# A change to a kernel

A Trainium2 kernel in Tile for eight cores. Each change is traced through the code before it is run; then its result is given, and at the end why.

## The inputs

From the reference program:

~~~python
D_MODEL = 1024
BATCH = 1
SEQ = 1024
DEPTH = 1
SB_HEADS = 16
SB_HEAD_DIM = 64
SB_WIDTH = SB_HEADS * SB_HEAD_DIM
SB_BLOCK = 128
GLA_HEADS = 4
GLA_KEY_WIDTH = D_MODEL // 2
GLA_VALUE_WIDTH = D_MODEL
GLA_DK = GLA_KEY_WIDTH // GLA_HEADS
GLA_DV = GLA_VALUE_WIDTH // GLA_HEADS
GLA_GATE_RANK = 16
GLA_GATE_TAU = 16.0
GLA_CHUNK = 64
D_FF = -(-8 * D_MODEL // (3 * 256)) * 256
RMS_EPS = 1e-6
IN_SIZES = (SB_WIDTH, SB_WIDTH, SB_WIDTH,
            GLA_KEY_WIDTH, GLA_KEY_WIDTH, GLA_VALUE_WIDTH, GLA_VALUE_WIDTH, GLA_GATE_RANK,
            D_MODEL, D_MODEL)
IN_WIDTH = sum(IN_SIZES)
kernel_name = "hybrid_stickbreak_gla_gated_block"
_drawn_inputs = setup_float32
def setup_float32(seed: int = 0) -> dict:
    key = jax.random.key(0)
    ks = jax.random.split(key, 16)
    f32 = jnp.float32
    nrm = lambda k, shape, fan_in: jax.random.normal(k, shape, f32) * (fan_in ** -0.5)
    gain = lambda k, shape: 1.0 + 0.02 * jax.random.normal(k, shape, f32)
    return {
        "x": jax.random.normal(ks[0], (BATCH, SEQ, D_MODEL), f32),
        "norm1_g": gain(ks[1], (DEPTH, D_MODEL)),
        "w_in": nrm(ks[2], (DEPTH, D_MODEL, IN_WIDTH), D_MODEL),
        "sb_q_norm_g": gain(ks[3], (DEPTH, SB_HEAD_DIM)),
        "sb_k_norm_g": gain(ks[4], (DEPTH, SB_HEAD_DIM)),
        "gla_gate_w2": nrm(ks[5], (DEPTH, GLA_GATE_RANK, GLA_KEY_WIDTH), GLA_GATE_RANK),
        "gla_gate_b": 0.1 * jax.random.normal(ks[6], (DEPTH, GLA_KEY_WIDTH), f32),
        "gla_out_norm_g": gain(ks[7], (DEPTH, GLA_DV)),
        "w_branch_sb": nrm(ks[8], (DEPTH, SB_WIDTH, D_MODEL), SB_WIDTH),
        "w_branch_gla": nrm(ks[9], (DEPTH, GLA_VALUE_WIDTH, D_MODEL), GLA_VALUE_WIDTH),
        "w_out": nrm(ks[10], (DEPTH, D_MODEL, D_MODEL), D_MODEL),
        "norm2_g": gain(ks[11], (DEPTH, D_MODEL)),
        "w_ffn_gate": nrm(ks[12], (DEPTH, D_MODEL, D_FF), D_MODEL),
        "w_ffn_up": nrm(ks[13], (DEPTH, D_MODEL, D_FF), D_MODEL),
        "w_ffn_down": nrm(ks[14], (DEPTH, D_FF, D_MODEL), D_FF),
    }
def setup_float32(seed=0):
    import zlib
    import numpy as np
    out = dict(_drawn_inputs(seed))
    spreads = {}
    factors = {'norm1_g': 3.243,
     'sb_q_norm_g': 22.578,
     'sb_k_norm_g': 29.11,
     'gla_gate_b': 3.792,
     'gla_out_norm_g': 8.0,
     'norm2_g': 11.349}
    for name, (base, spread) in spreads.items():
        noise = np.random.default_rng([zlib.crc32(name.encode()), seed]).standard_normal(out[name].shape)
        drawn = base * np.exp(spread * noise) if base else spread * noise
        out[name] = __import__('jax').numpy.asarray(drawn.astype(out[name].dtype))
    for name, factor in factors.items():
        out[name] = (out[name] * factor).astype(out[name].dtype)
    return out
def setup_inputs():
    return {k: jnp.asarray(v).astype(jnp.bfloat16) for k, v in setup_float32(0).items()}
~~~

## The kernel

This version passes the check below.

~~~python
from contextlib import ExitStack
import concourse.bass as bass
from concourse import mybir
F32 = mybir.dt.float32
BF = mybir.dt.bfloat16
FP = mybir.dt.float16
AF = mybir.ActivationFunctionType
ALU = mybir.AluOpType
AX = mybir.AxisListType
GROUPS = [list(range(8))]
EPS = 1e-6
SB0 = 14336
OT = SB0 + 4 * 4096 + 3 * 2080 + 4 * 2048
HT = OT + 2048
CW = HT + 16384
SL = [CW + 18688 + 16384 * j for j in range(3)]
XS = SL[2] + 16384
ON_ACT = ()
def input_shard_spec():
    four = ("core_a", "core_b")
    return {"gla_gate_w2": (None, None, four), "gla_gate_b": (None, four)}
def kernel(tc, ins, outs):
    nc = tc.nc
    out = outs[0]
    x = ins["x"][0]
    w_in = ins["w_in"][0].rearrange("(ko p) n -> p ko n", p=128)
    w_bsb = ins["w_branch_sb"][0].rearrange("(ko p) n -> p ko n", p=128)
    w_bgla = ins["w_branch_gla"][0].rearrange("(ko p) n -> p ko n", p=128)
    w_out = ins["w_out"][0].rearrange("(ko p) n -> p ko n", p=128)
    w_gate = ins["w_ffn_gate"][0].rearrange("(ko p) n -> p ko n", p=128)
    w_up = ins["w_ffn_up"][0].rearrange("(ko p) n -> p ko n", p=128)
    w_down = ins["w_ffn_down"][0].rearrange("(ko p) n -> p ko n", p=128)
    es = ExitStack()
    with es:
        pers = es.enter_context(tc.sbuf_pool(name="pers", bufs=1))
        big = es.enter_context(tc.sbuf_pool(name="big", bufs=1))
        KB = 1024
        ps = es.enter_context(tc.psum_pool(name="ps", bufs=1))
        idle = [0]
        def fill(t, lhsT, rhs=None):
            n, idle[0] = idle[0], 0
            for _ in range(n):
                if rhs is None:
                    tr(t[:, 0, :], lhsT[:], lhsT[:])
                else:
                    mm(t[:, 0:128], lhsT=lhsT[:], rhs=rhs[:], start=True, stop=True)
            return t
        def mm_ps():
            return fill(ps.tile([128, 512], F32, name="mm", tag="mm", bufs=3), bones, bones)
        def z_ps():
            return fill(ps.tile([128, 512], F32, name="z", tag="z", bufs=2), bones, bones)
        def tr_ps(dt):
            return fill(ps.tile([128, 8, 128], dt, name="tr", tag="tr", bufs=2), ident_f if dt == FP else ident_b)
        def o_ps():
            return fill(ps.tile([128, 512], F32, name="ops", tag="ops", bufs=1), bones, bones)
        ph1 = ExitStack()
        p1 = ph1.enter_context(tc.sbuf_pool(name="p1", bufs=1))
        def after(inst, prev):
            tc.add_manual_dep(inst.ins, prev.ins.name,
                              mybir.DependencyInfo(mybir.DependencyClass.NoSync, mybir.DependencyReason.DATA),
                              reason="act tables")
        last = {}
        def pinned(key, inst):
            if key in last:
                after(inst, last[key])
            last[key] = inst
            return inst
        def mm(*a, **k):
            return pinned("pe", nc.tensor.matmul(*a, **k))
        def tr(*a):
            return pinned("pe", nc.tensor.transpose(*a))
        def act(**k):
            return pinned("act", nc.scalar.activation(**k))
        def dve(what, **k):
            return pinned("dve", getattr(nc.vector, what)(**k))
        def pool(what, **k):
            return pinned("pool", getattr(nc.gpsimd, what)(**k))
        pid_s = nc.sync.partition_id()
        pid_g = nc.gpsimd.partition_id()
        ident_f = pers.tile([128, 128], FP, name="ident_f")
        ident_b = pers.tile([128, 128], BF, name="ident_b")
        ident_w = pers.tile([128, 128], F32, name="ident_w")
        ones = pers.tile([128, 128], F32, name="ones")
        nc.vector.memset(ones[:], 1.0)
        for idt in (ident_f, ident_b, ident_w):
            nc.gpsimd.affine_select(out=idt[:], in_=ones[:], pattern=[[-1, 128]], compare_op=ALU.is_equal,
                                    fill=0.0, base=0, channel_multiplier=1)
        nhalf = pers.tile([128, 16], F32, name="nhalf")
        nc.vector.memset(nhalf[:], -0.5)
        epst = pers.tile([128, 1], F32, name="epst")
        nc.vector.memset(epst[:], EPS)
        onesb = pers.tile([128, 1], BF, name="onesb")
        nc.vector.memset(onesb[:], 1.0)
        bones = pers.tile([128, 128], BF, name="bones")
        nc.vector.memset(bones[:], 0.0)
        for h in range(2):
            nc.vector.memset(bones[64 * h:64 * h + 64, 64 * h:64 * h + 64], 1.0)
        dmask = pers.tile([128, 32], F32, name="dmask")
        for b in range(4):
            nc.gpsimd.affine_select(out=dmask[32 * b:32 * b + 32, :], in_=ones[32 * b:32 * b + 32, 0:32],
                                    pattern=[[1, 32]], compare_op=ALU.is_ge, fill=0.0, base=0,
                                    channel_multiplier=-1)
        idle[0] = 36
        z_ps()
        xts = []
        def load_x(b):
            xt = big.tile([128, 1024], BF, name="xt%d" % b, offset=(0 if b < 4 else SL[2]) + 2 * (b % 4) * KB)
            nc.sync.dma_start(out=xt[:], in_=x[b * 128:(b + 1) * 128, :])
            xts.append(xt)
        w_row = big.tile([128, 8, 400], BF, name="w_row", offset=CW)
        w_t = [big.tile([128, 8, 128], BF, name="w_t%d" % j, offset=CW + 6400 + 2048 * j if j < 4 else 2048 * j) for j in range(6)]
        def col(dst, off):
            nc.sync.dma_start(out=dst, in_=w_in[:, :, bass.ds(off, 128)])
        load_x(0)
        g1 = pers.tile([128, 8], BF, name="g1")
        nc.scalar.dma_start(out=g1[:], in_=ins["norm1_g"][0].rearrange("(ko p) -> p ko", p=128))
        hd = pid_s // 2
        w_sk, w_sq, w_gk, w_gq, w_gs, w_gg = w_t
        load_x(1)
        col(w_row[:, :, 0:128], pid_s * 128 + 4096)
        nc.sync.dma_start(out=w_row[:, :, 128:144], in_=w_in[:, :, 6144:6160])
        load_x(2)
        load_x(3)
        col(w_row[:, :, 144:272], pid_s * 128 + 5120)
        load_x(4)
        col(w_row[:, :, 272:400], pid_s * 128 + 2048)
        for b in range(5, 8):
            load_x(b)
        col(w_sk[:], pid_s * 128 + 1024)
        col(w_sq[:], pid_s * 128)
        w2 = pers.tile([16, 128], BF, name="w2")
        nc.sync.dma_start(out=w2[:], in_=ins["gla_gate_w2"][0])
        gb = pers.tile([128, 1], BF, name="gb")
        nc.sync.dma_start(out=gb[:], in_=ins["gla_gate_b"][0].rearrange("(p o) -> p o", o=1))
        gqk = pers.tile([128, 2], BF, name="gqk")
        for j, nm in enumerate(("sb_q_norm_g", "sb_k_norm_g")):
            for h in range(2):
                nc.sync.dma_start(out=gqk[64 * h:64 * h + 64, j:j + 1],
                                    in_=ins[nm][0].rearrange("(p o) -> p o", o=1))
        gout = pers.tile([128, 128], BF, name="gout")
        half = pid_s % 2
        nc.sync.dma_start(out=gout[:], in_=ins["gla_out_norm_g"][0][bass.ds(half * 128, 128)].unsqueeze(0)
                            .to_broadcast([128, 128]))
        rmask = p1.tile([128, 4, 128], BF, name="rmask")
        nc.gpsimd.memset(rmask[:], 1.0)
        nc.gpsimd.memset(rmask[:, :, 0:1], 0.0)
        S = [p1.tile([128, 4, 128], BF, name="S%d" % hf) for hf in range(2)]
        for t in S:
            nc.gpsimd.memset(t[:], 0.0)
        ngb = pers.tile([128, 1], F32, name="ngb")
        gsc = pers.tile([128, 1], F32, name="gsc")
        g2 = pers.tile([128, 8], BF, name="g2")
        xo = pers.tile([128, 1024], BF, name="xo")
        col(w_gk[:], hd * 128 + 3584)
        col(w_gq[:], hd * 128 + 3072)
        nc.sync.dma_start(out=g2[:], in_=ins["norm2_g"][0].rearrange("(ko p) -> p ko", p=128))
        nc.sync.dma_start(out=xo[:], in_=x[bass.ds(pid_s * 128, 128), :])
        def rsqrt_mean(dst, ssum, n, w):
            nc.vector.tensor_scalar(out=dst, in0=ssum, scalar1=1.0 / n, scalar2=EPS, op0=ALU.mult, op1=ALU.add)
            nc.gpsimd.tensor_tensor(out=dst, in0=dst, in1=nhalf[:, 0:w], op=ALU.pow)
        hT = [big.tile([128, 8, 512], FP, name="hT%d" % hf, offset=HT + 8192 * hf) for hf in range(2)]
        osend = p1.tile([128, 8, 130], BF, name="osend")
        gsend = p1.tile([128, 8, 256], BF, name="gsend")
        og = pers.tile([128, 8, 130], BF, name="og")
        gall = pers.tile([128, 8, 256], BF, name="gall")
        oall = pers.tile([128, 8, 128], FP, name="oall")
        ss8 = pers.tile([128, 8], F32, name="ss8")
        oT = big.tile([128, 8, 128], FP, name="oT", offset=OT)
        cs = [big.tile([128, 4, 128], F32, name="cs%d" % hf, offset=XS + 12288 + 2048 * hf) for hf in range(2)]
        sqT = [p1.tile([128, 4, 128], FP, name="sqT%d" % hf) for hf in range(2)]
        skT = [p1.tile([128, 4, 128], FP, name="skT%d" % hf) for hf in range(2)]
        rks = [[p1.tile([128, 4, 2], F32, name="r%d%d" % (hf, j)) for j in range(2)] for hf in range(2)]
        dec = [p1.tile([128, 4, 1], F32, name="dec%d" % hf) for hf in range(2)]
        E = [{nm: p1.tile([128, 4, 128], BF, name="%s%d" % (nm, hf)) for nm in ("k128", "k64", "kD", "qD", "qi", "kl")}
             for hf in range(2)]
        sq4 = pers.tile([128, 4], F32, name="sq4")
        rg = pers.tile([128, 4], F32, name="rg")
        D = {}
        st = {}
        state = [None]
        count = {}
        steps = {}
        def step(*names):
            def reg(fn):
                for nm in names:
                    steps[nm[0]] = (fn, nm[1:])
                return fn
            return reg
        def slot(key, n):
            count[key] = count.get(key, -1) + 1
            return count[key] % n
        flat = lambda t: t[:].rearrange("p a b -> p (a b)")
        def blkview(t, blk):
            return flat(t).rearrange("p (n l) -> p n l", l=blk)
        def dtile():
            return big.tile([128, 4, 128], F32, name="d", offset=XS + 2048 * slot("d", 4))
        def mean(dst, ssum, n):
            dve("tensor_scalar", out=dst, in0=ssum, scalar1=1.0 / n, scalar2=EPS, op0=ALU.mult, op1=ALU.add)
        def rsqrt(dst, w):
            pool("tensor_tensor", out=dst, in0=dst, in1=nhalf[:, 0:w], op=ALU.pow)
        def t_proj(w, hf):
            pp = mm_ps()
            for ko in range(8):
                mm(pp[:], lhsT=w[:, ko, :], rhs=hT[hf][:, ko, :], start=ko == 0, stop=ko == 7)
            return pp
        blocks = range(8)
        halves = range(2)
        pairs = [(f, j) for f in range(2) for j in range(2)]
        @step(*[("sq%d" % b, b) for b in blocks])
        def _(b):
            junk = big.tile([128, 1024], BF, name="junk", offset=12 * KB)
            D["ss", b] = p1.tile([128, 1], F32, name="ss", tag="ss", bufs=8)
            act(out=junk[:], in_=xts[b][:], func=AF.Square, accum_out=D["ss", b][:])
        @step(*[("rs%d" % b, b) for b in blocks])
        def _(b):
            D["rs", b] = p1.tile([128, 1], F32, name="rs", tag="rs", bufs=8)
            mean(D["rs", b][:], D["ss", b][:], 1024)
        @step(*[("pw%d" % b, b) for b in blocks])
        def _(b):
            rsqrt(D["rs", b][:], 1)
        @step(*[("xn%d" % b, b) for b in blocks])
        def _(b):
            D["xn", b] = big.tile([128, 1024], FP, name="xn", offset=(8 + 2 * slot("xn", 2)) * KB)
            dve("tensor_scalar", out=D["xn", b][:], in0=xts[b][:], scalar1=D["rs", b][:], scalar2=None, op0=ALU.mult)
        @step(*[("T%d" % b, b) for b in blocks])
        def _(b):
            tp = D["T", b] = tr_ps(FP)
            for ko in range(8):
                tr(tp[:, ko, :], D["xn", b][:, ko * 128:(ko + 1) * 128], ident_f[:])
            D["nT"] = D.get("nT", 0) + 1
            if D["nT"] == 8:
                col(w_gg[:], pid_s * 128 + 7184)
                col(w_gs[:], pid_s * 128 + 6160)
        @step(*[("ht%d" % b, b) for b in blocks])
        def _(b):
            if b in ON_ACT:
                if b == ON_ACT[0]:
                    D["g1f"] = pers.tile([128, 8], F32, name="g1f")
                    dve("tensor_copy", out=D["g1f"][:], in_=g1[:])
                for ko in range(8):
                    act(out=hT[b // 4][:, ko, b % 4 * 128:b % 4 * 128 + 128], in_=D["T", b][:, ko, :], func=AF.Copy,
                        scale=D["g1f"][:, ko:ko + 1])
                return
            dve("tensor_tensor", out=hT[b // 4][:, :, b % 4 * 128:b % 4 * 128 + 128], in0=D["T", b][:],
                in1=g1[:].unsqueeze(2).to_broadcast([128, 8, 128]), op=ALU.mult)
        @step(*[("A%d" % b, b, 0) for b in blocks], *[("R%d" % b, b, 1) for b in blocks])
        def _(b, j):
            pp = D["rows", b, j] = mm_ps()
            c0, c1 = ((0, 144), (144, 400))[j]
            for ko in range(8):
                mm(pp[:, 0:c1 - c0], lhsT=hT[b // 4][:, ko, b % 4 * 128:b % 4 * 128 + 128], rhs=w_row[:, ko, c0:c1],
                   start=ko == 0, stop=ko == 7)
        @step(*[("ga%d" % b, b) for b in blocks])
        def _(b):
            D["gv", b] = p1.tile([128, 144], BF, name="gvlr", tag="gvlr", bufs=8)
            act(out=D["gv", b][:], in_=D["rows", b, 0][:, 0:144], func=AF.Copy)
        @step(*[("gb%d" % b, b) for b in blocks])
        def _(b):
            D["rv", b] = p1.tile([128, 256], FP, name="rsv", tag="rsv", bufs=8)
            act(out=D["rv", b][:], in_=D["rows", b, 1][:, 0:256], func=AF.Copy)
        @step(*[("lr%d" % f, f) for f in halves])
        def _(f):
            tp = D["lr", f] = tr_ps(BF)
            for b in range(4):
                tr(tp[0:16, b, :], D["gv", 4 * f + b][:, 128:144], ident_b[:])
        @step(*[("lre%d" % f, f) for f in halves])
        def _(f):
            D["lrT", f] = p1.tile([16, 4, 128], BF, name="lrT", tag="lrT", bufs=1)
            act(out=D["lrT", f][:], in_=D["lr", f][0:16, 0:4, :], func=AF.Copy)
        @step(*[("cum%d" % f, f) for f in halves])
        def _(f):
            D["cum", f] = mm_ps()
            mm(D["cum", f][:], lhsT=w2[:], rhs=D["lrT", f][:], start=True, stop=True)
        @step(*[("sp%d" % f, f) for f in halves])
        def _(f):
            if f == D.setdefault("first sp", f):
                dve("tensor_scalar", out=ngb[:], in0=gb[:], scalar1=-1.0, scalar2=None, op0=ALU.mult)
            D["sp", f] = dtile()
            act(out=flat(D["sp", f]), in_=D["cum", f][:], func=AF.Softplus, scale=-1.0, bias=ngb[:])
        @step(*[("cs%d" % f, f) for f in halves])
        def _(f):
            dve("tensor_tensor_scan", out=flat(cs[f]), data0=flat(rmask), data1=flat(D["sp", f]), initial=0.0,
                op0=ALU.mult, op1=ALU.add)
        @step(*[("d%s%d" % (c, f), c, f) for c in "ABCD" for f in halves])
        def _(c, f):
            blk, pos = {"A": (128, 63), "B": (64, 31), "C": (32, 15), "D": (128, 127)}[c]
            d = D["d", c, f] = dtile()
            v = blkview(cs[f], blk)
            (pool if c == "A" else dve)("tensor_tensor", out=blkview(d, blk), in0=v,
                                        in1=v[:, :, pos:pos + 1].to_broadcast([128, 512 // blk, blk]),
                                        op=ALU.subtract)
            if c == "C":
                dve("tensor_scalar", out=flat(d), in0=flat(d), scalar1=1280.0, scalar2=-1280.0, op0=ALU.min,
                    op1=ALU.max)
        def expo(out_, in_, sc):
            act(out=out_, in_=in_, func=AF.Exp, scale=sc)
        @step(*[("e%s%d" % (c, f), c, f) for c in "ABCDq" for f in halves])
        def _(c, f):
            e = E[f]
            if c == "q":
                expo(e["qi"][:], cs[f][:], -1.0 / 16)
                expo(dec[f][:], cs[f][:, :, 127:128], -1.0 / 16)
                return
            d = D["d", c, f]
            if c == "C":
                expo(e["kD"][:], d[:], 1.0 / 16)
                expo(e["qD"][:], d[:], -1.0 / 16)
            elif c == "D":
                expo(e["kl"][:], d[:], 1.0 / 16)
            else:
                blk = 128 if c == "A" else 64
                h = blk // 2
                ev, dv = blkview(e["k%d" % blk], blk), blkview(d, blk)
                expo(ev[:, :, 0:h], dv[:, :, 0:h], 1.0 / 16)
                expo(ev[:, :, h:blk], dv[:, :, h:blk], -1.0 / 16)
        @step(*[("SP%d%d" % p, *p) for p in pairs])
        def _(f, j):
            D["SP", f, j] = t_proj((w_sk, w_sq)[j], f)
        @step(*[("sk%d%d" % p, *p) for p in pairs])
        def _(f, j):
            D["sq", f, j] = p1.tile([128, 512], BF, name="sqk", tag="sqk", bufs=2)
            act(out=D["sq", f, j][:], in_=D["SP", f, j][:], func=AF.Square)
        @step(*[("ev%d%d" % p, *p) for p in pairs])
        def _(f, j):
            if j == 1:
                dve("tensor_copy", out=flat(sqT[f]), in_=D["SP", f, j][:])
                return
            if f == D.setdefault("first ev", f):
                dve("tensor_tensor", out=gsc[:], in0=gqk[:, 0:1], in1=gqk[:, 1:2], op=ALU.mult)
                dve("tensor_scalar", out=gsc[:], in0=gsc[:], scalar1=0.125, scalar2=None, op0=ALU.mult)
            D["kp", f] = big.tile([128, 4, 128], F32, name="kp%d" % f, offset=XS + 8192 + 2048 * f)
            dve("tensor_scalar", out=flat(D["kp", f]), in0=D["SP", f, j][:], scalar1=gsc[:], scalar2=None,
                op0=ALU.mult)
        @step(*[("sm%d%d" % p, *p) for p in pairs])
        def _(f, j):
            qs = D["sm", f, j] = o_ps()
            for b in range(4):
                mm(qs[:, 2 * b:2 * b + 2], lhsT=D["sq", f, j][:, b * 128:(b + 1) * 128],
                   rhs=bones[:, 0:128:64], start=True, stop=True)
        @step(*[("rr%d%d" % p, *p) for p in pairs])
        def _(f, j):
            mean(rks[f][j][:].rearrange("p a b -> p (a b)"), D["sm", f, j][:, 0:8], 64)
        @step(*[("pr%d%d" % p, *p) for p in pairs])
        def _(f, j):
            rv = rks[f][j][:].rearrange("p a b -> p (a b)")
            rsqrt(rv, 8)
            if j == 1:
                pool("tensor_scalar", out=rv, in0=rv, scalar1=-1.0, scalar2=None, op0=ALU.mult)
        @step(*[("rk%d" % f, f) for f in halves])
        def _(f):
            D["rk", f] = p1.tile([128, 4, 2, 64], FP, name="rkb", tag="rkb", bufs=1)
            pool("tensor_copy", out=D["rk", f][:], in_=rks[f][0][:].unsqueeze(3).to_broadcast([128, 4, 2, 64]))
        @step(*[("key%d" % f, f) for f in halves])
        def _(f):
            bc = D["bc", f] = mm_ps()
            for b in range(4):
                mm(bc[:, b * 128:(b + 1) * 128], lhsT=D["rk", f][:, b].rearrange("p h d -> p (h d)"),
                   rhs=ident_f[:], start=True, stop=True)
        @step(*[("kT%d" % f, f) for f in halves])
        def _(f):
            dve("tensor_tensor", out=flat(skT[f]), in0=flat(D["kp", f]), in1=D["bc", f][:], op=ALU.mult)
        @step(*[("gp%d%d" % p, *p) for p in pairs])
        def _(f, j):
            D["gp", f, j] = t_proj((w_gk, w_gq)[j], f)
        @step(*[("ge%d%d" % p, *p) for p in pairs])
        def _(f, j):
            t = D["g", f, j] = p1.tile([128, 4, 128], BF, name="gkq%d" % j, tag="gkq%d" % j, bufs=2)
            act(out=flat(t), in_=D["gp", f, j][:], func=AF.Copy, scale=(1.0, 128.0 ** -0.5)[j])
        @step(*[("pk%d" % f, f, 0) for f in halves], *[("pq%d" % f, f, 1) for f in halves])
        def _(f, j):
            src = D["g", f, j]
            for blk in (128, 64):
                h = blk // 2
                sl = (slice(0, h), slice(h, blk))[j]
                ev = blkview(E[f]["k%d" % blk], blk)[:, :, sl]
                dve("tensor_tensor", out=ev, in0=ev, in1=blkview(src, blk)[:, :, sl], op=ALU.mult)
            for nm in (("kD", "kl"), ("qD",))[j]:
                dve("tensor_tensor", out=E[f][nm][:], in0=E[f][nm][:], in1=src[:], op=ALU.mult)
        @step(*[("pi%d" % f, f) for f in halves])
        def _(f):
            pool("tensor_tensor", out=E[f]["qi"][:], in0=E[f]["qi"][:], in1=D["g", f, 1][:], op=ALU.mult)
        @step(*[("s64%d" % f, f) for f in halves])
        def _(f):
            s64, kq = mm_ps(), E[f]["k128"]
            D["s64", f] = s64
            for c in range(4):
                mm(s64[0:64, c * 64:(c + 1) * 64], lhsT=kq[:, c, 0:64], rhs=kq[:, c, 64:128], start=True, stop=True)
        @step(*[("e64%d" % f, f) for f in halves])
        def _(f):
            act(out=S[f][0:64, :, 64:128], in_=D["s64", f][0:64, 0:256].rearrange("p (c i) -> p c i", c=4),
                func=AF.Copy)
        @step(*[("s32%d" % f, f) for f in halves])
        def _(f):
            s32, kq = mm_ps(), E[f]["k64"]
            D["s32", f] = s32
            for c in range(4):
                for hh in range(2):
                    o0 = 64 * hh
                    mm(s32[o0:o0 + 32, c * 32:(c + 1) * 32], lhsT=kq[:, c, o0:o0 + 32],
                       rhs=kq[:, c, o0 + 32:o0 + 64], start=True, stop=True)
        @step(*[("e32%d" % f, f) for f in halves])
        def _(f):
            for hh in range(2):
                o0 = 64 * hh
                act(out=S[f][o0:o0 + 32, :, o0 + 32:o0 + 64],
                    in_=D["s32", f][o0:o0 + 32, 0:128].rearrange("p (c i) -> p c i", c=4), func=AF.Copy)
        @step(*[("sD%d" % f, f) for f in halves])
        def _(f):
            sD = D["sD", f] = mm_ps()
            for c in range(4):
                for b in range(4):
                    mm(sD[32 * b:32 * b + 32, c * 32:(c + 1) * 32], lhsT=E[f]["kD"][:, c, 32 * b:32 * b + 32],
                       rhs=E[f]["qD"][:, c, 32 * b:32 * b + 32], start=True, stop=True, tile_position=(0, 32 * b))
        @step(*[("eDD%d" % f, f) for f in halves])
        def _(f):
            for b in range(4):
                sl = slice(32 * b, 32 * b + 32)
                dve("tensor_tensor", out=S[f][sl, :, sl], in0=D["sD", f][sl, 0:128].rearrange("p (c i) -> p c i", c=4),
                    in1=dmask[sl].unsqueeze(1).to_broadcast([32, 4, 32]), op=ALU.mult)
        @step(*[("kl%d" % f, f) for f in halves])
        def _(f):
            tp = D["klp", f] = tr_ps(BF)
            for c in range(4):
                tr(tp[:, c, :], E[f]["kl"][:, c, :], ident_b[:])
        @step(*[("kle%d" % f, f) for f in halves])
        def _(f):
            D["klr", f] = p1.tile([128, 4, 128], BF, name="klr", tag="klr", bufs=2)
            act(out=D["klr", f][:], in_=D["klp", f][:, 0:4, :], func=AF.Copy)
        @step(*[("up%d" % f, f) for f in halves])
        def _(f):
            up = D["up", f] = mm_ps()
            for c in range(4 - f):
                mm(up[:, c * 128:(c + 1) * 128], lhsT=D["klr", f][:, c, :], rhs=D["gv", 4 * f + c][:, 0:128],
                   start=True, stop=True)
        @step(*[("us%d" % f, f) for f in halves])
        def _(f):
            D["us", f] = p1.tile([128, 4, 128], F32, name="us", tag="us", bufs=1)
            n = 4 - f
            act(out=D["us", f][:, 0:n, :], in_=D["up", f][:].rearrange("p (c i) -> p c i", c=4)[:, 0:n, :],
                func=AF.Copy)
        @step(*[("st%d%d" % (f, c), f, c) for f in halves for c in range(4 - f)])
        def _(f, c):
            cur = D["us", f][:, c, :]
            sb = p1.tile([128, 128], BF, name="stb", tag="stb", bufs=7)
            if state[0] is not None:
                t = p1.tile([128, 128], F32, name="state", tag="state", bufs=2)
                pool("tensor_scalar", out=t[:], in0=state[0], scalar1=dec[f][:, c, :], scalar2=None, op0=ALU.mult)
                pool("tensor_tensor", out=t[:], in0=t[:], in1=cur, op=ALU.add)
                cur = t[:]
            pool("tensor_copy", out=sb[:], in_=cur)
            st[4 * f + c] = sb
            state[0] = cur
        @step(*[("si%d" % f, f) for f in halves])
        def _(f):
            sr = D["sr", f] = p1.tile([128, 4, 128], BF, name="sr", tag="sr", bufs=2)
            for b in range(4):
                act(out=sr[:, b, :], in_=D["rv", 4 * f + b][:, 0:128], func=AF.Sigmoid)
        @step(*[("sma%d" % f, f, 0) for f in halves], *[("smb%d" % f, f, 2) for f in halves])
        def _(f, b0):
            sr = D["sr", f]
            for b in (b0, b0 + 1):
                pool("tensor_tensor", out=sr[:, b, :], in0=sr[:, b, :], in1=D["rv", 4 * f + b][:, 0:128], op=ALU.mult)
        @step(*[("smc%d" % f, f) for f in halves])
        def _(f):
            sr = D["sr", f]
            pool("tensor_tensor", out=sr[:], in0=sr[:], in1=gout[:].unsqueeze(1).to_broadcast([128, 4, 128]),
                 op=ALU.mult)
        @step(*[("out%d" % f, f) for f in halves])
        def _(f):
            op = D["out", f] = mm_ps()
            for c4 in range(4):
                c = 4 * f + c4
                dst = op[:, c4 * 128:(c4 + 1) * 128]
                mm(dst, lhsT=S[f][:, c4, :], rhs=D["gv", c][:, 0:128], start=True, stop=c == 0)
                if c > 0:
                    mm(dst, lhsT=E[f]["qi"][:, c4, :], rhs=st[c - 1][:], start=False, stop=True)
        @step(*[("oq%d" % f, f) for f in halves])
        def _(f):
            opv = D["out", f][:].rearrange("p (c i) -> p c i", c=4)
            for c4 in range(4):
                osq = p1.tile([128, 128], BF, name="osq", tag="osq", bufs=2)
                act(out=osq[:], in_=opv[:, c4, :], func=AF.Square, accum_out=ss8[:, 4 * f + c4:4 * f + c4 + 1])
            D["ob", f] = p1.tile([128, 4, 128], BF, name="ob", tag="ob", bufs=1)
            act(out=D["ob", f][:], in_=opv, func=AF.Copy)
        @step(*[("om%d" % f, f) for f in halves])
        def _(f):
            cl = slice(4 * f, 4 * f + 4)
            pool("tensor_tensor", out=osend[:, cl, 0:128], in0=D["ob", f][:], in1=D["sr", f][:], op=ALU.mult)
            pool("tensor_copy", out=osend[:, cl, 128], in_=ss8[:, cl])
            pool("tensor_tensor", out=osend[:, cl, 129], in0=ss8[:, cl], in1=osend[:, cl, 128], op=ALU.subtract)
        @step(*[("G%d%d" % p, *p) for p in pairs])
        def _(j, f):
            D["G", j, f] = t_proj((w_gg, w_gs)[j], f)
        @step(*[("Ge%d%d" % p, *p) for p in pairs])
        def _(j, f):
            act(out=gsend[:, 4 * f:4 * f + 4, 128 * j:128 * j + 128],
                in_=D["G", j, f][:].rearrange("p (c i) -> p c i", c=4), func=AF.Sigmoid)
        PO = SB0 + 4 * 4096
        TO = PO + 3 * 2080
        pieces = [(i, c) for i in blocks for c in range(1 + i // 4)]
        heads = [(i, h) for i in blocks for h in halves]
        @step(*[("z%d%d" % p, *p) for p in pieces])
        def _(i, c):
            if c == 0:
                for h in range(2):
                    D["nb", i, h] = big.tile([128, 1024], F32, name="nb", offset=SB0 + 4096 * slot("nb", 4))
            wc = min(512, 128 * (i + 1) - 512 * c)
            D["z", i, c] = zs = [z_ps(), z_ps()]
            for h in range(2):
                hp = slice(64 * h, 64 * h + 64)
                mm(zs[h][:, 0:wc], lhsT=sqT[i // 4][hp, i % 4, :], rhs=skT[c][hp, 0:wc // 128, :],
                   start=True, stop=True)
        @step(*[("g%d%d%d" % (i, c, h), i, c, h) for i, c in pieces for h in halves])
        def _(i, c, h):
            wc = min(512, 128 * (i + 1) - 512 * c)
            act(out=D["nb", i, h][:, 512 * c:512 * c + wc], in_=D["z", i, c][h][:, 0:wc], func=AF.Sigmoid,
                scale=rks[i // 4][1][:, i % 4, h:h + 1])
        @step(*[("mk%d%d" % p, *p) for p in heads])
        def _(i, h):
            W = 128 * (i + 1)
            nb = D["nb", i, h]
            pool("affine_select", out=nb[:, W - 128:W], in_=nb[:, W - 128:W], pattern=[[-1, 128]],
                 compare_op=ALU.is_gt, fill=1.0, base=0, channel_multiplier=1)
        @step(*[("sc%d%d" % p, *p) for p in heads])
        def _(i, h):
            W = 128 * (i + 1)
            P = D["P", i, h] = big.tile([128, 1025], FP, name="P", offset=PO + 2080 * slot("P", 3))
            pinned("dve", nc.vector.memset(P[:, W:W + 1], 1.0))
            rev = D["nb", i, h][:, 0:W][:, ::-1]
            dve("tensor_tensor_scan", out=P[:, 0:W][:, ::-1], data0=rev, data1=rev, initial=1.0,
                op0=ALU.mult, op1=ALU.min)
        @step(*[("su%d%d" % p, *p) for p in heads])
        def _(i, h):
            W = 128 * (i + 1)
            P = D["P", i, h]
            w = D["w", i, h] = big.tile([128, 1024], FP, name="w", offset=2048 * slot("w", 4))
            dve("tensor_tensor", out=w[:, 0:W], in0=P[:, 1:W + 1], in1=P[:, 0:W], op=ALU.subtract)
        @step(*[("B%d%d" % p, *p) for p in heads])
        def _(i, h):
            tp = D["B", i, h] = tr_ps(FP)
            for j in range(i + 1):
                tr(tp[:, j, :], D["w", i, h][:, j * 128:(j + 1) * 128], ident_f[:])
        @step(*[("we%d%d" % p, *p) for p in heads])
        def _(i, h):
            wT = D["wT", i, h] = big.tile([128, 8, 128], FP, name="wT", offset=TO + 2048 * slot("wT", 4))
            act(out=wT[:, 0:i + 1, :], in_=D["B", i, h][:, 0:i + 1, :], func=AF.Copy)
        @step(*[("C%d" % i, i) for i in blocks])
        def _(i):
            op = D["C", i] = o_ps()
            for j in range(i + 1):
                for h in range(2):
                    mm(op[64 * h:64 * h + 64, 0:128], lhsT=D["rv", j][:, 128 + 64 * h:192 + 64 * h],
                       rhs=D["wT", i, h][:, j, :], start=j == 0, stop=j == i)
        @step(*[("ce%d" % i, i) for i in blocks])
        def _(i):
            act(out=oT[:, i, :], in_=D["C", i][:, 0:128], func=AF.Copy)
        def load(ap, off, nk=8, nn=1024):
            t = big.tile([128, 8192], BF, name="wr", offset=off)
            v = t[:].rearrange("p (k n) -> p k n", k=nk)
            nc.sync.dma_start(out=v, in_=ap)
            return v
        def t_mm(wv, rhs, n):
            pp = mm_ps()
            for q in range(4):
                c0 = n * 512 + q * 128
                for ko in range(8):
                    mm(pp[:, q * 128:(q + 1) * 128], lhsT=wv[:, ko, c0:c0 + 128], rhs=rhs[:, ko, :],
                       start=ko == 0, stop=ko == 7)
            return pp, pp[:].rearrange("p (c i) -> p c i", c=4)
        @step(("q4",))
        def _():
            dve("tensor_reduce", out=sq4[:], in_=og[:, :, 128:130].rearrange("p (h a) c -> p h a c", a=2),
                axis=AX.XY, op=ALU.add)
            mean(rg[:], sq4[:], 256)
        @step(("pg",))
        def _():
            rsqrt(rg[:], 4)
        @step(("on",))
        def _():
            ogn = D["ogn"] = big.tile([128, 8, 128], BF, name="ogn", offset=8 * KB)
            for h in range(4):
                sl = slice(2 * h, 2 * h + 2)
                dve("tensor_scalar", out=ogn[:, sl, :], in0=og[:, sl, 0:128], scalar1=rg[:, h:h + 1], scalar2=None,
                    op0=ALU.mult)
        @step(("oT",))
        def _():
            tp = D["ogp"] = tr_ps(BF)
            for ko in range(8):
                tr(tp[:, ko, :], D["ogn"][:, ko, :], ident_b[:])
        @step(("oTe",))
        def _():
            D["ogT"] = big.tile([128, 8, 128], BF, name="ogT", offset=10 * KB)
            dve("tensor_copy", out=D["ogT"][:], in_=D["ogp"][:])
            D["t1"] = big.tile([128, 8, 128], BF, name="t1", offset=12 * KB)
        @step(("xt",))
        def _():
            tp = D["xt"] = tr_ps(BF)
            for ko in range(8):
                tr(tp[:, ko, :], xo[:, ko * 128:(ko + 1) * 128], ident_b[:])
        @step(("xte",))
        def _():
            xT = D["xT"] = big.tile([128, 8, 128], BF, name="xT", offset=CW + 16384)
            act(out=xT[:], in_=D["xt"][:], func=AF.Copy)
        @step(("bg0", 0), ("bg1", 1))
        def _(n):
            D["bg", n] = t_mm(wbg, D["ogT"], n)[1]
        @step(("t10", 0), ("t11", 1))
        def _(n):
            cl = slice(4 * n, 4 * n + 4)
            dve("tensor_tensor", out=D["t1"][:, cl, :], in0=D["bg", n], in1=gall[:, cl, 0:128], op=ALU.mult)
        ORDER = """
        sq0 rs0 sq1 pw0 xn0 rs1 pw1 W1 T0 xn1 ht0 W8 T1 sq2 ht1 W7 A0 sq3 rs2 ga0 pw2 W5 A1 rs3 pw3 xn2 ga1 sq4 xn3
        W6 T2 T3 ht2 R1 sq5 rs4 ht3 pw4 A2 R2 gb1 rs5 xn4 ga2 pw5 sq6 xn5 T4 sq7 A3 rs6 ht4 pw6 T5 gb2 SP00 ga3 xn6
        rs7 ht5 pw7 xn7 lr0 sk00 ev00 T6 lre0 sm00 A4 ht6 T7 ga4 A5 rr00 ht7 pr00 A6 ga5 cum0 ga6 A7 sp0 rk0 SP10
        ga7 cs0 lr1 sk10 gp11 dC0 dA0 lre1 ev10 dB0 sm10 cum1 ge11 rr10 SP11 pr10 sp1 eC0 cs1 gp00 ev11 sk11 dD0 eB0
        eD0 sm11 gp10 rr11 eq0 pr11 ge00 eA0 eq1 pk0 R7 dA1 ge10 pi1 dC1 key0 eA1 kl0 R4 gb7 kle0 kT0 rk1 eC1 dD1
        up0 z70 dB1 key1 us0 kT1 eB1 st00 st01 eD1 pq1 gb4 g700 pk1 xt xte W17 gp01 st02 st03 g701 s641 kl1 ge01 z71 kle1
        pq0 pi0 R3 g711 g710 s640 mk71 gb3 sc71 mk70 W3 z60 e640 e641 g600 W4 up1 sD0 R0 g601 us1 eDD0 z61 st10 gb0
        R6 g611 sc70 si0 SP01 st11 gb6 g610 su70 mk60 mk61 sc60 smb0 z50 sk01 s321 R5 st12 g500 e321 g501 sm01 ev01
        B70 sma0 gb5 z51 rr01 si1 su71 G11 smc0 su60 g511 g510 sc61 we70 sma1 B60 smb1 Ge11 B71 we60 su61 mk51 z40
        smc1 sc51 s320 we71 B61 sD1 G01 mk50 g401 pr01 g400 sc50 e320 we61 z41 out0 su50 Ge01 su51 C6 g410 g411 mk40
        eDD1 oq0 B50 mk41 z30 sc41 B51 out1 ce6 om0 g301 C7 sc40 g300 G10 ce7 we51 mk31 mk30 sc31 oq1 z20 su31 G00
        su40 g201 om1 su41 g200 sc30 Ge10 we50 mk21 X1 mk20 su30 W1 z10 Ge00 sc21 B40 g101 B30 C5 we40 mk11 sc20
        g100 Xg W2 B41 ce5 sc11 mk10 we30 z00 we41 q4 W4 B31 pg su21 g001 W3 C4 g000 su20 we31 sc10 B21 mk01 ce4
        mk00 su10 W1 B20 we21 sc01 C3 su01 B10 su11 we20 on ce3 W5 B01 we10 C2 we01 sc00 B11 oT ce2 su00 we11 B00 C1
        oTe we00 ce1 W5 C0 bg1 ce0 X2 bg0 t11 t10
        """.split()
        def run(names):
            for nm in names:
                if nm[0] == "W":
                    idle[0] = int(nm[1:])
                else:
                    fn, args = steps[nm]
                    fn(*args)
        run(ORDER[:34])
        wbg = load(w_bgla, SL[0])
        sends = {"X1": (og, osend), "Xg": (gall, gsend), "X2": (oall, oT)}
        at = sorted(ORDER.index(nm) for nm in sends)
        run(ORDER[34:at[0]])
        with tc.collective(replica_groups=GROUPS, shared_outs=[og[:], gall[:], oall[:]], sems=3) as cc:
            sems = dict(zip(sends, cc.sems))
            trigs = []
            for nm in ORDER[at[0]:at[2] + 1]:
                if nm in sends:
                    dst, src = sends[nm]
                    inc = cc.remote_dma_broadcast_einops(dst[:], src[:], remote_sem=sems[nm],
                                                         rearrange="R p S f -> S p R f")
                    trigs.append(cc.last_trigger)
                    cc.wait_inc(sems[nm], inc, acquire=[dst[:]])
                else:
                    run([nm])
        run(ORDER[at[2] + 1:])
        ph1.close()
        p2 = es.enter_context(tc.sbuf_pool(name="p2", bufs=1, reuse_waits="tile"))
        wbs = load(w_bsb, SL[1])
        wo = load(w_out, SL[2])
        t1 = D["t1"]
        xT = D["xT"]
        g2f = p2.tile([128, 8], F32, name="g2f")
        nc.vector.tensor_copy(out=g2f[:], in_=g2[:])
        xTg = p2.tile([128, 8, 128], BF, name="xTg")
        nc.vector.tensor_tensor(out=xTg[:], in0=xT[:], in1=g2[:].unsqueeze(2).to_broadcast([128, 8, 128]),
                                op=ALU.mult)
        def groups(pp, k, lhs, rhs, early):
            for k0, k1 in ((0, early), (early, 8)):
                for q in range(k):
                    for ko in range(k0, k1):
                        mm(pp[:, q * 128:(q + 1) * 128], lhsT=lhs(q, ko), rhs=rhs[:, ko, :],
                           start=(ko == 0 if early == 8 else q + ko == 0),
                           stop=(ko == 7 if early == 8 else q + ko == k + 6))
        SPLIT = [[(0, 2), (2, 4)], [(0, 2), (2, 3), (3, 4)]]
        mT = p2.tile([128, 8, 128], BF, name="mT")
        for c0, c1 in ((0, 4), (4, 6), (6, 7), (7, 8)):
            pp = mm_ps()
            cl, w = slice(c0, c1), c1 - c0
            for c in range(c0, c1):
                for ko in range(8):
                    mm(pp[:, (c - c0) * 128:(c - c0 + 1) * 128], lhsT=wbs[:, ko, c * 128:(c + 1) * 128],
                       rhs=oall[:, ko, :], start=ko == 0, stop=ko == 7)
            mt = p2.tile([128, 4, 128], F32, name="mt", tag="mt", bufs=2)
            nc.vector.tensor_tensor(out=mt[:, 0:w], in0=pp[:, 0:w * 128].rearrange("p (c i) -> p c i", c=w),
                                    in1=gall[:, cl, 128:256], op=ALU.mult)
            nc.vector.tensor_tensor(out=mT[:, cl, :], in0=mt[:, 0:w], in1=t1[:, cl, :], op=ALU.add)
        x2g = p2.tile([128, 8, 128], BF, name="x2g")
        x2h = p2.tile([128, 8, 128], FP, name="x2h")
        x2q = p2.tile([128, 8, 128], BF, name="x2q")
        for c0, c1 in ((0, 4), (4, 6), (6, 7), (7, 8)):
            pp = z_ps() if c0 == 6 else mm_ps()
            w = c1 - c0
            pv = pp[:, 0:w * 128].rearrange("p (c i) -> p c i", c=w)
            if c0 == 0:
                groups(pp, 4, lambda q, ko: wo[:, ko, q * 128:q * 128 + 128], mT, 6)
            for c in range(c0, c1):
                if c0:
                    for ko in range(8):
                        mm(pp[:, (c - c0) * 128:(c - c0 + 1) * 128], lhsT=wo[:, ko, c * 128:(c + 1) * 128],
                           rhs=mT[:, ko, :], start=ko == 0, stop=ko == 7)
            for c in range(c0, c1):
                nc.vector.scalar_tensor_tensor(out=x2g[:, c, :], in0=pv[:, c - c0, :], scalar=g2f[:, c:c + 1],
                                               in1=xTg[:, c, :], op0=ALU.mult, op1=ALU.add)
            cl = slice(c0, c1)
            x2 = p2.tile([128, 4, 128], F32, name="x2", tag="x2", bufs=2)
            nc.vector.tensor_tensor(out=x2[:, 0:w], in0=pv, in1=xT[:, cl, :], op=ALU.add)
            nc.scalar.activation(out=x2q[:, cl, :], in_=x2[:, 0:w], func=AF.Square)
            nc.gpsimd.tensor_copy(out=x2h[:, cl, :], in_=x2[:, 0:w])
        chunks = [(n * 512, 512) for n in range(5)] + [(2560, 256)]
        GU = [XS, CW, HT, HT - 16384, HT - 32768, XS]
        def row_rms():
            s2 = o_ps()
            for ko in range(8):
                mm(s2[:, 0:1], lhsT=x2q[:, ko, :], rhs=onesb[:], start=ko == 0, stop=ko == 7)
            rs2 = p2.tile([128, 1], F32, name="rs2")
            rsqrt_mean(rs2[:], s2[:, 0:1], 1024, 1)
            dg = p2.tile([128, 128], F32, name="dg")
            nc.vector.tensor_scalar(out=dg[:], in0=ident_w[:], scalar1=rs2[:], scalar2=None, op0=ALU.mult)
            return dg
        def spread(dg):
            R_ps = o_ps()
            mm(R_ps[:, 0:128], lhsT=ones[:], rhs=dg[:], start=True, stop=True)
            R = p2.tile([128, 128], F32, name="R")
            nc.vector.tensor_copy(out=R[:], in_=R_ps[:, 0:128])
            return R
        gate = []
        def load_gu(n):
            f0, fw = chunks[n]
            t = big.tile([128, 2, 8, fw], BF, name="gu%d" % n, offset=GU[n])
            for j, wsrc in enumerate((w_gate, w_up)):
                a = nc.sync.dma_start(out=t[:, j], in_=wsrc[:, :, f0:f0 + fw])
                if n == 2:
                    gate.append(a)
                    tc.add_manual_dep(a.ins, trigs[1 + j].ins.name,
                                      mybir.DependencyInfo(mybir.DependencyClass.Sync, mybir.DependencyReason.DATA),
                                      reason="the exchange goes first")
                elif n > 2:
                    after(a, gate[-1])
            return t
        def load_d(n):
            t = big.tile([128, 22, 256], BF, name="wd%d" % n, offset=[SL[0], SL[1], SL[2], CW][n])
            after(nc.sync.dma_start(out=t[:], in_=w_down[:, :, n * 256:(n + 1) * 256]), gate[-1])
            return t
        gus = [load_gu(n) for n in range(5)]
        wds = []
        aT = p2.tile([128, 22, 128], BF, name="aT")
        for n, (f0, fw) in enumerate(chunks):
            k = fw // 128
            gp, upp = mm_ps(), mm_ps()
            for j, pp in ((0, gp), (1, upp)):
                if n == 0 and j == 1:
                    dg = row_rms()
                groups(pp, k, lambda q, ko: gus[n][:, j, ko, q * 128:(q + 1) * 128], x2g, 6 if n + j == 0 else 8)
            if n == 0:
                R = spread(dg)
                gus.append(load_gu(5))
                wds += [load_d(n_) for n_ in range(3)]
            if n == 1:
                wds.append(load_d(3))
            Rb = R[:].unsqueeze(1).to_broadcast([128, k, 128])
            gr = p2.tile([128, 4, 128], F32, name="gr", tag="gr", bufs=2)
            nc.vector.tensor_tensor(out=gr[:, 0:k], in0=gp[:, 0:fw].rearrange("p (c i) -> p c i", c=k), in1=Rb,
                                    op=ALU.mult)
            sl_ = p2.tile([128, 4, 128], F32, name="silu", tag="silu", bufs=2)
            nc.scalar.activation(out=sl_[:, 0:k], in_=gr[:, 0:k], func=AF.Silu)
            ur = p2.tile([128, 4, 128], F32, name="ur", tag="ur", bufs=2)
            nc.vector.tensor_tensor(out=ur[:, 0:k], in0=upp[:, 0:fw].rearrange("p (c i) -> p c i", c=k), in1=Rb,
                                    op=ALU.mult)
            nc.vector.tensor_tensor(out=aT[:, 4 * n:4 * n + k, :], in0=sl_[:, 0:k], in1=ur[:, 0:k], op=ALU.mult)
        fin = p2.tile([128, 1024], BF, name="fin")
        cols = [(0, 256), (256, 256), (512, 256), (768, 128), (896, 128)]
        trig = {}
        OUT = {0: [(0, 256)], 256: [(256, 512)], 512: [], 768: [], 896: [(512, 768), (768, 1024)]}
        rx = big.tile([128, 8, 1024], BF, name="rx", offset=HT)
        with tc.collective(replica_groups=GROUPS, shared_outs=[rx[:]], sems=len(cols)) as cc:
            for (c0, cw), sem in zip(cols, cc.sems):
                sl = slice(c0, c0 + cw)
                wv, w0 = wds[c0 // 256], c0 % 256
                yp = z_ps()
                for k2 in range(22):
                    mm(yp[:, 0:cw], lhsT=aT[:, k2, :], rhs=wv[:, k2, w0:w0 + cw], start=k2 == 0, stop=k2 == 21)
                    if k2 == 0:
                        for j in range(cw // 128):
                            mm(yp[:, j * 128:(j + 1) * 128], lhsT=x2h[:, c0 // 128 + j, :], rhs=ident_f[:],
                               start=False, stop=False)
                nc.vector.tensor_copy(out=fin[:, sl], in_=yp[:, 0:cw])
                dst = rx[:, :, sl]
                inc = cc.remote_dma_broadcast_einops(dst, fin[:, sl], remote_sem=sem, repeat="R p f -> S p R f")
                cc.wait_inc(sem, inc, acquire=[dst])
                trig[c0] = cc.last_trigger
                for o0, o1 in OUT[c0]:
                    a = nc.sync.dma_start(out=out[0, :, o0:o1].rearrange("(r p) f -> p r f", p=128),
                                          in_=rx[:, :, o0:o1])
                    if o0 == 512:
                        tc.add_manual_dep(a.ins, trig[768].ins.name,
                                          mybir.DependencyInfo(mybir.DependencyClass.Sync,
                                                               mybir.DependencyReason.DATA),
                                          reason="the last send goes first")
~~~

## The check

Each version is built for the chip and then run in the instruction-level simulator with its race detector on. The run must end, and the outputs must be finite and agree with the reference within bounds. A version can fail by a data race, a semaphore race, a deadlock, NaN or inf, wrong values, a read of memory that it has not written, or a refusal by the build. The simulator fills memory that was never written with NaN and refuses most reads of bytes that still belong to an earlier tile. Tile gives a tile its slot at its first write; tiles of one tag take their slots in the order in which the code first writes them, while other ready work may be reordered; a deadlock over slots is found when the kernel is built.

## Change 1, to the kernel above

~~~diff
--- before.py
+++ after.py
@@ -1,5 +1,6 @@
 from contextlib import ExitStack
 import concourse.bass as bass
+from concourse.replica_groups import CoreAddress, get_dma_mask_from_physical, logical_to_physical_core_id
 from concourse import mybir
 F32 = mybir.dt.float32
 BF = mybir.dt.bfloat16
@@ -766,12 +767,9 @@
             nc.vector.tensor_tensor(out=aT[:, 4 * n:4 * n + k, :], in0=sl_[:, 0:k], in1=ur[:, 0:k], op=ALU.mult)
         fin = p2.tile([128, 1024], BF, name="fin")
         cols = [(0, 256), (256, 256), (512, 256), (768, 128), (896, 128)]
-        trig = {}
-        OUT = {0: [(0, 256)], 256: [(256, 512)], 512: [], 768: [], 896: [(512, 768), (768, 1024)]}
         rx = big.tile([128, 8, 1024], BF, name="rx", offset=HT)
         with tc.collective(replica_groups=GROUPS, shared_outs=[rx[:]], sems=len(cols)) as cc:
-            for (c0, cw), sem in zip(cols, cc.sems):
-                sl = slice(c0, c0 + cw)
+            for c0, cw in cols:
                 wv, w0 = wds[c0 // 256], c0 % 256
                 yp = z_ps()
                 for k2 in range(22):
@@ -780,16 +778,17 @@
                         for j in range(cw // 128):
                             mm(yp[:, j * 128:(j + 1) * 128], lhsT=x2h[:, c0 // 128 + j, :], rhs=ident_f[:],
                                start=False, stop=False)
-                nc.vector.tensor_copy(out=fin[:, sl], in_=yp[:, 0:cw])
-                dst = rx[:, :, sl]
-                inc = cc.remote_dma_broadcast_einops(dst, fin[:, sl], remote_sem=sem, repeat="R p f -> S p R f")
-                cc.wait_inc(sem, inc, acquire=[dst])
-                trig[c0] = cc.last_trigger
-                for o0, o1 in OUT[c0]:
-                    a = nc.sync.dma_start(out=out[0, :, o0:o1].rearrange("(r p) f -> p r f", p=128),
-                                          in_=rx[:, :, o0:o1])
-                    if o0 == 512:
-                        tc.add_manual_dep(a.ins, trig[768].ins.name,
-                                          mybir.DependencyInfo(mybir.DependencyClass.Sync,
-                                                               mybir.DependencyReason.DATA),
-                                          reason="the last send goes first")
+                nc.vector.tensor_copy(out=fin[:, c0:c0 + cw], in_=yp[:, 0:cw])
+            for arm in tc.SwitchCoreId([mybir.EngineType.Pool]):
+                rank = arm.logical % 8
+                phys = [logical_to_physical_core_id(arm.logical - rank + r, arm.node_id_4) for r in range(8)]
+                root = CoreAddress.from_physical(phys[0])
+                masks = [get_dma_mask_from_physical(p, phys[0]) for p in phys]
+                for (c0, cw), sem in zip(cols, cc.sems):
+                    sl = slice(c0, c0 + cw)
+                    cc.remote_dma(rx[:, rank, sl], fin[:, sl], remote_sem=sem, pid=root.pnc, routing_id=root.rid,
+                                  dma_engine_mask=masks[rank])
+                    if rank == 0:
+                        cc.wait_inc(sem, sum(bin(m).count("1") for m in masks), acquire=[rx[:, :, sl]])
+            for o0, o1 in ((0, 256), (256, 512), (512, 768), (768, 1024)):
+                nc.sync.dma_start(out=out[0, :, o0:o1].rearrange("(r p) f -> p r f", p=128), in_=rx[:, :, o0:o1])
~~~

### Trace

1. The hunks, in the diff's order.
 - Import: adds `CoreAddress`, `get_dma_mask_from_physical` and `logical_to_physical_core_id`. No buffer.
 - Before the collective: removes `trig` and `OUT`. `rx`, `[128, 8, 1024]` BF at `HT`, stays.
 - Loop header: `zip(cols, cc.sems)` becomes `for c0, cw in cols`, so the matmul loop no longer touches semaphores.
 - Evacuation: the copy into `fin[:, c0:c0 + cw]` keeps its range. The broadcast, its `wait_inc`, the interleaved output DMAs and the manual dependency go.
 - New `tc.SwitchCoreId([mybir.EngineType.Pool])`: one arm per core, five `cc.remote_dma` calls per arm into `rx[:, rank, sl]` at the root, and a `wait_inc` only where `rank == 0`.
 - New final loop: four output DMAs from `rx` on the sync queue, outside the switch.

2. The matmul loop. The trips are c0 = 0, 256, 512, 768, 896 with cw = 256, 256, 256, 128, 128. At c0 = 0, `wds[0]` is read at w0 = 0; at 512, `wds[2]` at 0; at 896, 896 // 256 = 3 and w0 = 128, columns 128 to 255 of `wds[3]`. The residual uses `x2h[:, 7, :]` on the last trip. None of this changed.
 The PSUM tag `z` has two slots. Is a third `z_ps()` blocked now that the sends come later? Each `yp` has its last reader in `nc.vector.tensor_copy(out=fin...)`, which does not wait for a send. Trip 2 takes trip 0's slot once that copy is done. No cycle.
 The residual matmuls follow k2 = 0, whose `start=True` is the only `first_mm` in the bank. For cw = 256 that matmul sets the bits of columns 0 to 255, and the residual accumulates over the same columns. The Trainium skill's PSUM page states this behaviour. Unchanged and closed.

3. `fin` as the source of the sends. The five copies cover 0–256, 256–512, 512–768, 768–896 and 896–1024, all 1024 columns. Each arm's `fin[:, sl]` uses the same ranges, and the copies precede the switch in the code on the same tile, so the read depends on them. `fin` is never rewritten. No reuse hazard.

4. Addresses and shapes. For rank 0 the destination is `rx[:, 0, 0:256]`, `[128, 256]`, against source `fin[:, 0:256]`, `[128, 256]`. For rank 3, c0 = 512: `rx[:, 3, 512:768]`. For rank 7, c0 = 896: `rx[:, 7, 896:1024]`. The largest index is 7 × 1024 + 1023 = 8191, inside 8192. Both sides are BF in SBUF, so no cast.
 Do eight senders overlap? The rank dimension separates them and `cols` separates the five sends of one core. On the root all 8 × 1024 elements per partition are covered exactly once.

5. Core arithmetic. `GROUPS` is cores 0 to 7. For logical 0, rank = 0 and `phys` is built from 0 + r; for logical 5, rank = 5 and 5 − 5 + r gives the same eight. `root` is therefore the same in the arms of logical 0 to 7, physical core of logical 0.

6. Semaphore counts. Each column has its own semaphore from five `cc.sems`. Each of eight senders uses `masks[rank]`, and the root waits for `sum(bin(m).count("1") for m in masks)`. Could the wait pass with one sender missing? If each selected engine posts one increment, the sum is reached only when all eight complete. The DMA page of the Trainium skill says each participating engine posts a +1 after its data, and only the full count means that everything landed. The count is consistent with that; the encoding inside `remote_dma` is not printed. No two columns share a semaphore, so one column's increments cannot meet another's wait.

7. Deadlock. The root's Pool issues its five sends interleaved with waits: send column 0, wait for column 0 from all eight, then send column 1. Does any other core need the root's column 1 to send its own? Cores 1 to 7 have only sends in their arms, with no wait on the root's data. Hence the root's wait for column 0 is met. The handshake that frees the root's `rx` region belongs to `tc.collective`, which still names `shared_outs=[rx[:]]`; its body is left out.

8. Earlier occupants of the `rx` bytes. `rx` occupies HT to HT + 16384: 8 × 1024 × 2 bytes. `GU[2]` is `HT`, and `gu2` is `[128, 2, 8, 512]` BF, 2 × 8 × 512 × 2 = 16384 bytes. Thus the previous contents are exactly the gate and up weights of chunk 2, and before that `hT`. `gu2` was last read by the chunk n = 2 matmuls.

9. Who writes `rx` on each core? In the removed version, `cc.remote_dma_broadcast_einops(dst, fin[:, sl], ..., repeat="R p f -> S p R f")` sent to every core, and every core executed `cc.wait_inc(sem, inc, acquire=[dst])`. All eight cores had a full `rx`.
 In the new version the only write is `cc.remote_dma(rx[:, rank, sl], ..., pid=root.pnc, routing_id=root.rid)`. On core 5 this writes core 0's SBUF, not core 5's. No other line writes `rx` on cores 1 to 7, and nothing acquires it there, because the acquire stands under `if rank == 0`.

10. Who reads `rx`? The last loop, `nc.sync.dma_start(out=out[0, :, o0:o1]..., in_=rx[:, :, o0:o1])`, is outside the switch and has no condition on rank. It runs on all eight cores.
 On core 0, first trip o0:o1 = 0:256, all eight ranks' column 0 has landed, given the wait. Last trip 768:1024 uses columns 3 and 4, both waited for.
 On core 5, first trip, `rx[:, :, 0:256]` covers bytes that no store has reached under the name `rx`. Physically they still hold `gu2`. The check states that most reads of bytes still belonging to an earlier tile are refused. If the collective's declaration resets them instead, they count as never written, memory that the simulator fills with NaN.

11. Could those copies be harmless because only core 0's `out` counts? The design suggests that intent: one root receives everything. Which core's `out` is compared is not shown. Even then, the read of the stale bytes is executed by cores 1 to 7, and the check forbids the read itself, independent of the comparison. The escape is that the declaration through `shared_outs` counts as a claim and that NaN on those cores is not compared; neither is printed.

12. Remaining places. Dropping the manual dependency on `trig[768]` removes an ordering described as "the last send goes first"; the data edges do not depend on it. On the root, the sync DMAs read `rx` after `acquire` inside an arm, so their ordering rests on Tile carrying dependencies out of the switch. Its language rule schedules a conditional as one unit, which supports that. The `trigs[1 + j]` used by `load_gu(2)` comes from the first collective and remains. The new sends are SBUF to SBUF, so no engine restriction on PSUM applies.

13. Weighing. Counts, slices, the root's waits and PSUM use hold. The fault is that seven cores read `rx` in the four output DMAs with no local write, over bytes last held by `gu2`. This happens on every schedule. A refused read of unwritten or foreign bytes is the expected first failure; NaN in those cores' outputs is the second reading, and a pass remains possible only if nothing on cores 1 to 7 is inspected.

Verdict before the run: it reads memory that it has not written, or goes out of bounds (chance of passing: 27 in 100).

### Result

The version read memory that it had not written, or went out of bounds.

~~~text
concourse.bass_interp.WorkerFailure: Worker process crashed during simulation: 3 (exit code 1), 5 (exit code 1)
Worker 3 raised RuntimeError: Attempt to read data for sbuf tensor rx_2287 (id: 296) accessed memory that's potentially conflicting with
- gu2_1841 (line 727, id: 265)
(The other workers' errors are in this exception's `raised`, and on stderr.)
~~~

## Trying a fix

Step 9 with step 10 found this: workers 3 and 5 read `rx_2287`, whose bytes at `HT` still belong to `gu2_1841` of line 727, because only core 0 receives anything. The repair tried here confines the four reads to `rank == 0`; they sit on Pool, the only engine the switch lists.

~~~diff
--- before.py
+++ after.py
@@ -791,4 +791,6 @@
                     if rank == 0:
                         cc.wait_inc(sem, sum(bin(m).count("1") for m in masks), acquire=[rx[:, :, sl]])
-            for o0, o1 in ((0, 256), (256, 512), (512, 768), (768, 1024)):
-                nc.sync.dma_start(out=out[0, :, o0:o1].rearrange("(r p) f -> p r f", p=128), in_=rx[:, :, o0:o1])
+                if rank == 0:
+                    for o0, o1 in ((0, 256), (256, 512), (512, 768), (768, 1024)):
+                        nc.gpsimd.dma_start(out=out[0, :, o0:o1].rearrange("(r p) f -> p r f", p=128),
+                                            in_=rx[:, :, o0:o1])
~~~

Cores 1 to 7 no longer read `rx`. On core 0 each output DMA follows the announced counts in the same arm, and all five sends are written before the first of them, so no send waits for an output. The new risk is that `out` of cores 1 to 7 stays unwritten; if the check compares every core's copy, that second fault now shows. The count that `remote_dma` posts is also untested, since the first fault may have hidden it. Chance of passing: 55 in 100.

The patched version passed the check.

The pass confirms that guarding the four reads, with their move to Pool, suffices and that the unwritten `out` of cores 1 to 7 does not fail this check; it was not run on a chip. The patch cures the fault and keeps the single root. It gives up issuing the stores from sync; that move to Pool was not tested alone. The cause's "workers 3 and 5 read `rx_2287`" goes too far: the message gives this error for worker 3, and for worker 5 only exit code 1.

## Why change 1 failed

The rule that decides is the check's own: most reads of bytes that still belong to an earlier tile are refused, and the message shows that the read of `rx` was. On cores 1 to 7 nothing is written to `rx`, so its bytes still belong to `gu2`. In the kernel before the change, the pushing broadcast filled every core's `rx`, and each core's later read waited for that count. A chip would likely just store stale weights there (not run).

The trace in hindsight. Steps 9 and 10 decided it. Step 7 is false where it says "send column 0, wait for column 0 from all eight, then send column 1": `cc.wait_inc` as called here executes nothing and holds no engine; later accesses to the acquired `rx` slices wait, and so does the end of the kernel. Step 9's "every core executed" has the same error, and step 6's "the root waits for" holds only of those later accesses and of the end of the kernel, where every announced count is waited for. Step 6's mask count rested on an unprinted encoding; the patched version, whose root reads rest on it, passed. Step 12's open point closes: a reader after the join waits for the largest count over the arms. So step 9's "nothing acquires it there" is false for the failing version's reads, though no data lands there. The first result settles step 10: declaring `rx` in `shared_outs` claimed no bytes, and the shown error is a refusal, not NaN. The pass answers step 11's question about the other cores' `out`: leaving it unwritten does not fail the check. Step 5 relied on unprinted core mapping.

To carry over. When a broadcast to all cores becomes a send to one root, check every local read of the receive buffer that still runs on the other cores: a declared count or `shared_outs` entry writes nothing there, and the bytes may still belong to an earlier tile.
